# A change to a kernel

A Trainium2 kernel in raw Bass. Each change is traced through the code before it is run; then its result is given, and at the end why.

## The inputs

From the reference program:

~~~python
D_MODEL = 1024
BATCH = 1
SEQ = 1024
DEPTH = 1
DEC_BATCH = 8
DEC_SEQ = 1
PAST_LEN = 8192
PAGE_SIZE = 128
D_POOL = D_MODEL // 2
D_MLSTM = D_MODEL - D_POOL
POOL_WINDOWS = (2, 4, 8, 16)
POOL_GROUPS = len(POOL_WINDOWS)
POOL_GC = D_POOL // POOL_GROUPS
POOL_BUF = max(POOL_WINDOWS) - 1
NH = 4
DH = D_MLSTM // NH
MLSTM_CHUNK = 64
D_FF = 4 * D_MODEL
IN_DIM = D_POOL + 4 * D_MLSTM + 2 * NH
ALPHA = (2.0 * DEPTH) ** 0.25
BETA = (8.0 * DEPTH) ** -0.25
LN_EPS = 1e-5
kernel_name = "hymba_pool_mlstm_deepnorm_step"
_drawn_inputs = setup_inputs
def setup_inputs(seed: int = 0) -> dict:
    key = jax.random.key(seed)
    ks = jax.random.split(key, 24)
    nrm = jax.random.normal
    f32 = jnp.float32
    x_prompt = nrm(ks[0], (BATCH, SEQ, D_MODEL), f32)
    x_sample = nrm(ks[1], (DEC_BATCH, DEC_SEQ, D_MODEL), f32)
    state_pool = nrm(ks[2], (DEPTH, DEC_BATCH, POOL_BUF, D_POOL), f32)
    state_C = 0.5 * nrm(ks[3], (DEPTH, DEC_BATCH, NH, DH, DH), f32)
    state_n = 0.5 * nrm(ks[4], (DEPTH, DEC_BATCH, NH, DH), f32)
    state_m = nrm(ks[5], (DEPTH, DEC_BATCH, NH), f32)
    w_in = nrm(ks[6], (DEPTH, D_MODEL, IN_DIM), f32) * D_MODEL ** -0.5
    i_bias = 0.1 * nrm(ks[7], (DEPTH, NH), f32)
    f_bias = jnp.broadcast_to(jnp.linspace(3.0, 6.0, NH, dtype=f32), (DEPTH, NH)) + 0.1 * nrm(ks[8], (DEPTH, NH), f32)
    b_gate = jnp.concatenate([i_bias, f_bias], axis=-1)
    w_pool = nrm(ks[9], (DEPTH, POOL_GROUPS, POOL_GC, POOL_GC), f32) * POOL_GC ** -0.5
    pool_scale = 1.0 + 0.02 * nrm(ks[10], (DEPTH, D_POOL), f32)
    w_out = nrm(ks[11], (DEPTH, D_MODEL, D_MODEL), f32) * (D_MODEL ** -0.5) * BETA
    ln1_g = 1.0 + 0.02 * nrm(ks[12], (DEPTH, D_MODEL), f32)
    ln1_b = 0.02 * nrm(ks[13], (DEPTH, D_MODEL), f32)
    w_ff1 = nrm(ks[14], (DEPTH, D_MODEL, D_FF), f32) * D_MODEL ** -0.5
    b_ff1 = 0.02 * nrm(ks[15], (DEPTH, D_FF), f32)
    w_ff2 = nrm(ks[16], (DEPTH, D_FF, D_MODEL), f32) * (D_FF ** -0.5) * BETA
    b_ff2 = 0.02 * nrm(ks[17], (DEPTH, D_MODEL), f32)
    ln2_g = 1.0 + 0.02 * nrm(ks[18], (DEPTH, D_MODEL), f32)
    ln2_b = 0.02 * nrm(ks[19], (DEPTH, D_MODEL), f32)
    return {"x_prompt": x_prompt, "x_sample": x_sample,
            "state_pool": state_pool, "state_C": state_C, "state_n": state_n, "state_m": state_m,
            "w_in": w_in, "b_gate": b_gate, "w_pool": w_pool, "pool_scale": pool_scale,
            "w_out": w_out, "ln1_g": ln1_g, "ln1_b": ln1_b, "w_ff1": w_ff1, "b_ff1": b_ff1,
            "w_ff2": w_ff2, "b_ff2": b_ff2, "ln2_g": ln2_g, "ln2_b": ln2_b}
def setup_inputs(seed=0):
    import zlib
    import numpy as np
    out = dict(_drawn_inputs(seed))
    spreads = {}
    factors = {'pool_scale': 21.752,
     'ln1_g': 2.777,
     'b_ff1': 4.704,
     'b_ff2': 18.593,
     'ln2_g': 8.333,
     'ln2_b': 8.223,
     'ln1_b': 6.832}
    for name, (base, spread) in spreads.items():
        noise = np.random.default_rng([zlib.crc32(name.encode()), seed]).standard_normal(out[name].shape)
        drawn = base * np.exp(spread * noise) if base else spread * noise
        out[name] = jnp.asarray(drawn.astype(out[name].dtype))
    for name, factor in factors.items():
        out[name] = (out[name] * factor).astype(out[name].dtype)
    return out
~~~

## The kernel

This version passes the check below. Parts that the changes do not touch are left out, as marked.

~~~python
from contextlib import ExitStack
import concourse.bass as bass
from concourse import mybir
F32, F32R = mybir.dt.float32, mybir.dt.float32r
ACT = mybir.ActivationFunctionType
ALU = mybir.AluOpType
AX = mybir.AxisListType
P = 128
SEQ, NS = 1024, 8
D = 1024
KC = D // P
NT = SEQ + NS
# ... lines 13 to 18 left out
DFF = 4 * D
FG = 512
NG = DFF // FG
HALF = NT // 2
HB = HALF // 2
NCL = 2
NSU = DFF // 256 - NCL
NOP = 7
GROUPS = ((0, 4), (4, 4), (8, 3), (11, 3))
UW = 256
# ... lines 29 to 45 left out
def build_layer(nc, a):
    ctx = ExitStack()
    with ctx:
# ... lines 49 to 56 left out
        XROW = NT * 4
# ... lines 58 to 63 left out
        XH = at("x_hi", [P, KC, NT], o_xh, F32R)
        XL = at("x_lo", [P, KC, NT], o_xl, F32R)
        Y = at("y_acc", [P, KC, NT], o_r1)
        RAW = at("w_raw", [P, 2, KC * UW], o_raw)
        WH = at("w_hi", [P, 2, KC * UW], o_wh, F32R)
        WL = at("w_lo", [P, 2, KC * UW], o_wl, F32R)
# ... lines 70 to 75 left out
        SLOT = 22528
        o_fa = o_raw + 2 * SLOT
        SR = [at(f"s_raw{q}", [P, KC, UW], o_raw + SLOT * q) for q in range(2)]
        SRL = [at(f"s_raw_lo{q}", [P, KC, UW], o_raw + SLOT * q, F32R) for q in range(2)]
        SS = [at(f"s_sum{q}", [P, 3, 4 * P], o_raw + SLOT * q + 8192) for q in range(2)]
        SSL = [at(f"s_sum_lo{q}", [P, 3, 4 * P], o_raw + SLOT * q + 8192, F32R) for q in range(2)]
        SH = [at(f"s_hi{q}", [P, 4, 4 * P], o_raw + SLOT * q + 14336, F32R) for q in range(2)]
# ... lines 83 to 89 left out
        DR = [at(f"d_raw{x}", [P, 4, 512], o_raw + 8192 * x) for x in range(9)]
# ... lines 91 to 130 left out
        CST = put("const_T", [P, 92])
        SMALL = put("small", [P, 64])
# ... lines 133 to 138 left out
        RL = at("w_raw_lo", [P, 2, KC * UW], o_raw, F32R)
# ... lines 140 to 155 left out
        HT = at("h_unit", [P, 2, NT], o_fa)
        TMP = at("up_tmp", [P, 2, HALF], o_fa + 2 * XROW)
# ... lines 158 to 166 left out
        TL = [at(f"t{x + 2}_lo", [P, 4, HALF], o_top[x] + TOP, F32R) for x in range(3)]
        TH = [at(f"t{x + 2}_hi", [P, 4, HALF], o_top[x], F32R) for x in range(3)]
        assert o_xn + 2 * TOP <= o_end and o_raw + 9 * 8192 <= o_end
        TPH = at("tq_hi", [P, 3, 2, HB], o_r1, F32R)
        TPR = at("tq_sum", [P, 3, 2, HB], o_r1 + 6208)
        TPL = at("tq_lo", [P, 3, 2, HB], o_r1 + 6208, F32R)
        IWR = at("iw_raw", [P, 4, UW], o_r1 + 12416)
        IWRL = at("iw_raw_lo", [P, 4, UW], o_r1 + 12416, F32R)
        IWH = at("iw_hi", [P, NOP, UW], o_r1 + 4 * XROW, F32R)
        IWS = at("iw_sum", [P, 3, UW], o_r1 + 6 * XROW)
# ... lines 177 to 182 stand in the diff
        NN = at("n_nat", [P, P], R["u_nat"])
        two = [ctx.enter_context(nc.psum_tensor(f"bank{i}", [P, 2, 512], F32)) for i in range(4)]
        bank = [two[i // 2][:, i % 2, :] for i in range(8)]
        PA, PC, PD = [two[2], two[0]], two[3], two[1]
        B_, S_, T_, D_, N_ = bank[3:8]
        IN_A, IN_B = bank[6][:, 0:HB], bank[7][:, 0:HB]
# ... lines 189 to 212 left out
        sn_out, qk_in, vs_in, qC_ready = sem("sn_out"), sem("qk_in"), sem("vs_in"), sem("qC_ready")
# ... lines 214 to 223 left out
        squared, var_ready, ln_rstd = stT_read, stT_ready, colT_read
        SQ0, VAR0, RSTD0 = 2, 2, 3
        xv_ready, x1_hi, x1_lo = sem("xv_ready"), sem("x1_hi"), sem("x1_lo")
        in_done, in_copied, in_added = kvT_ready, v_ready, kw_ready
        iw_sum, iw_hi, iw_lo = P_ready, E_ready, qi_ready
# ... lines 229 to 235 stand in the diff
        up_done, up_copied, up_added = sem("up_done"), sem("up_copied"), sem("up_added")
        relu_even, relu_22, sq_even, sq_22, sq_21, t_out = (
            sem("relu_even"), sem("relu_22"), sem("sq_even"), sem("sq_22"), sem("sq_21"), sem("t_out"))
        hc_out = [sem("hc_out0"), sem("hc_out1")]
        op_out = [sem(f"op_out{x}") for x in range(NOP)]
# ... lines 241 to 244 left out
        dn_done, z_copied, dn_added, combined = sem("dn_done"), sem("z_copied"), sem("dn_added"), sem("combined")
# ... lines 246 to 258 left out
        def halves(ap):
            return ap.rearrange("p (i n) -> p i n", i=2)
        def pair_sum(pp):
            return pp[:, :, 0:HB]
        B11, T4, B21, T1, T2, T3, B22 = range(NOP)
# ... lines 264 to 299 left out
        def at_unit(j, r):
            return lambda k, c: j * (2 * k) + (k * r + c)
# ... lines 302 to 307 left out
        y_d = nc.dram_tensor("x1_d", (P, KC, NT), F32, kind="Internal").ap()
        def at_pair(j, ahead=0):
            return lambda base, k, c: j * k + (base + k * (ahead - 1) + c)
# ... lines 311 to 357 left out
        G1, B1, B2, PS, BF = 0, 8, 16, 24, 28
# ... lines 359 to 411 left out
        def _(sp):
# ... lines 413 to 491 left out
            for i in range(NCL):
                s = U_FFN + i
                sp.wait_ge(lo_done, s - 1)
                sp.dma_start(wslot(RAW, s), w1_v[:, :, UW * i:UW * (i + 1)]).then_inc(raw_in[s % 2], 16)
            def load_unit(j, r):
# ... lines 497 to 512 stand in the diff
                store(j, r, T1, HT[:, 0:1, HALF:NT])
                sp.wait_ge(t_out, n(4, 3))
                store(j, r, T2, TMP[:, 1:2, :])
            def store_last(j, r):
                n = at_unit(j, r)
                sp.wait_ge(sq_21, n(1, 1))
                store(j, r, B21, HT[:, 1:2, 0:HALF])
                sp.wait_ge(t_out, n(4, 4))
                store(j, r, T4, TU[:, 1:2, :])
            def load_w(g, x, dst):
                p0, n = GROUPS[g]
                cols = slice(512 * (x in (A21, A22)), 512 * (x in (A21, A22)) + 512)
                sp.dma_start(dst, w2q_v[:, p0:p0 + n, x in (A12, A22), cols]).then_inc(dw_in[x], 16)
            def load_h(t):
                g, i, n = op_of(t)
                p0 = GROUPS[g][0]
                sp.wait_ge(op_out[i], 16 * (p0 + n))
                sp.dma_start(h_slot(t, XLS), ops_v[i, :, p0:p0 + n, :]).then_inc(dh_in[t % 3], 16)
            sp.wait_ge(lo_done, U_FFN + 2)
            load_unit(0, 0)
            for b in range(NBLK):
                sp.wait_ge(sq_c, 4 * (b + 1))
# ... lines 535 to 553 stand in the diff
            load_w(0, A21, a21_raw(0))
            load_w(0, A22, DR[1][:, :, :])
# ... lines 556 to 562 stand in the diff
            for x in range(NOP):
                sp.wait_ge(op_out[x], 16 * NSU)
            for t in range(1, NOP * len(GROUPS)):
                g, i, _ = op_of(t)
                more = g + 1 < len(GROUPS)
                sp.wait_ge(dn_done, 4 * t)
                if 3 <= t + 2 < NOP * len(GROUPS):
# ... lines 570 to 601 left out
        def _(pool):
# ... lines 603 to 711 left out
            def load_iw(j, ahead=0):
                for r in range(2):
                    pool.dma_start(IWR[:, 2 * r:2 * r + 2, :].rearrange("p q (k n) -> p (q k) n", k=2),
                                   w1_v[:, 4:8, bass.ds(j * (2 * UW) + UW * (NCL + 2 * ahead + r), P)]).then_inc(iw_in, 16)
            pool.wait_ge(xv_ready, KC * NBLK)
            for i in range(4):
                pool.dma_start(y_d[:, 2 * i:2 * i + 2, :], Y[:, 2 * i:2 * i + 2, :]).then_inc(y_out, 16)
            pool.wait_ge(y_out, DMA0 + 64)
            pool.wait_ge(t_sum, 5)
            load_iw(1)
            b11, b12, b21, b22 = (Y[:, 4 + 2 * (x // 2):6 + 2 * (x // 2), HB * (x % 2):HB * (x % 2 + 1)] for x in range(4))
            G.tensor_tensor(T1S[:, :, :], b12, b11, ALU.subtract).then_inc(iw_sum, 1)
            pool.wait_ge(iw_sum, IS0 + 1)
            G.tensor_tensor(TPR[:, 0, :, :], b22, T1S[:, :, :], ALU.subtract).then_inc(iw_sum, 1)
            G.tensor_tensor(TPR[:, 1, :, :], b22, b12, ALU.subtract).then_inc(iw_sum, 1)
            pool.wait_ge(iw_sum, IS0 + 2)
            G.tensor_tensor(TPR[:, 2, :, :], b21, TPR[:, 0, :, :], ALU.subtract).then_inc(iw_sum, 1)
            pool.wait_ge(iw_hi, IH0 + 1)
            G.tensor_tensor(TPL[:, :, :, :], TPR[:, :, :, :], TPH[:, :, :, :].bitcast(F32), ALU.subtract).then_inc(iw_lo, 1)
            pool.wait_ge(iw_hi, IH0 + 2)
# ... lines 732 to 744 stand in the diff
            pool.wait_ge(gb_in, 32)
            for t, (t0, n) in enumerate(L2T[:8]):
                if t < N_NORMED:
                    pool.wait_ge(l2_norm, 2 * t + 2)
# ... lines 749 to 757 left out
        def _(act):
# ... lines 759 to 1053 left out
            def s_hi_12(n, r, quarters=2):
                act.wait_ge(s_in[r], n(8, 16) if r == 0 else n(8, 8))
                if quarters == 1:
                    A(SH[r][:, 0, :].rearrange("p (k n) -> p k n", n=P), SR[r][:, 0:4, 0:P], ACT.Copy).then_inc(s_hi, 1)
                    return
                A(SH[r][:, 0:2, :].rearrange("p i (k n) -> p (i k) n", n=P), SR[r][:, :, 0:P], ACT.Copy).then_inc(s_hi, 1)
            def s_hi_34(n, r):
                act.wait_ge(s_sum, n(4, 2))
                A(SH[r][:, 2:4, :], SS[r][:, 0:2, :], ACT.Copy).then_inc(s_hi, 1)
            def up_unit(j, r, first=False):
# ... lines 1064 to 1098 left out
                A(HT[:, 0, :], HT[:, 0, :], ACT.Square).then_inc(sq_even, 1)
                if r:
                    iw_hi_sums(1)
                else:
                    act.wait_ge(iw_sum, IS0 + 4)
                    A(TPH[:, :, :, :], TPR[:, :, :, :], ACT.Copy).then_inc(iw_hi, 1)
                hidden_21(n, r)
            def hidden_21(n, r):
                act.wait_ge(up_done, n(7, 7))
                act.wait_ge(op_out[B21], n(16, 0))
                A(halves(HT[:, 1, 0:HALF]), pair_sum(PA[r]), ACT.Relu, bias=SMALL[:, 5 + 2 * r:6 + 2 * r]).then_inc(up_copied, 1)
                act.wait_ge(up_copied, n(4, 4))
                A(HT[:, 1, 0:HALF], HT[:, 1, 0:HALF], ACT.Square).then_inc(sq_21, 1)
            def iw_hi_raw(j, ahead=0):
                act.wait_ge(iw_sum, at_pair(j, ahead)(IS0 + 4, 4, 3))
                A(IWH[:, 0:4, :], IWR[:, :, :], ACT.Copy).then_inc(iw_hi, 1)
# ... lines 1115 to 1129 stand in the diff
                A(HT[:, 1, HALF:NT], HT[:, 1, HALF:NT], ACT.Square).then_inc(sq_22, 1)
            def hidden_even(n, r):
# ... lines 1132 to 1188 stand in the diff
            def w_hi_part(t):
                g, i, n = op_of(t)
                if i in (0, 1, 2):
                    act.wait_ge(dw_in[(A11, A22, A12)[i]], 16 * (g + 1))
                else:
                    act.wait_ge(d_sum, 4 * g + (2, 3, 2, 4)[i - 3])
                if t == 0:
                    act.wait_ge(up_done, 7 * (NSU - 1) + 4)
                elif t < 3:
                    act.wait_ge(up_done, 7 * (NSU - 1) + 6)
                else:
                    act.wait_ge(dn_done, 4 * (t - 2))
                A(w_hi_slot(t), DR[w_home(t)][:, 0:n, :], ACT.Copy).then_inc(dw_hi, 1)
            def h_hi_part(t):
                act.wait_ge(dh_in[t % 3], 16 * (t // 3 + 1))
                if t == 1:
                    act.wait_ge(d_sum, 2)
                A(h_slot(t, XH), h_slot(t, XLS), ACT.Copy).then_inc(dh_hi, 1)
# ... lines 1207 to 1306 left out
        def _(dve):
# ... lines 1308 to 1834 left out
            def s_lo_12(n, r, quarters=2):
                dve.wait_ge(s_hi, n(5, 1))
                dve.wait_ge(s_sum, n(4, 4))
                if quarters == 1:
                    V.tensor_tensor(SRL[r][:, 0:4, 0:P], SR[r][:, 0:4, 0:P],
                                    SH[r][:, 0, :].bitcast(F32).rearrange("p (k n) -> p k n", n=P), ALU.subtract).then_inc(s_lo, 1)
                    return
                V.tensor_tensor(SRL[r][:, :, 0:P], SR[r][:, :, 0:P],
                                SH[r][:, 0:2, :].bitcast(F32).rearrange("p i (k n) -> p (i k) n", n=P), ALU.subtract).then_inc(s_lo, 1)
            def s_lo_34(n, r):
                dve.wait_ge(s_hi, n(5, 2))
                V.tensor_tensor(SSL[r][:, 0:2, :], SS[r][:, 0:2, :], SH[r][:, 2:4, :].bitcast(F32), ALU.subtract).then_inc(s_lo, 1)
            def s_lo_5(n, r):
                dve.wait_ge(s_hi, n(5, 3))
                V.tensor_tensor(SRL[r][:, 0:4, P:2 * P], SR[r][:, 0:4, P:2 * P],
                                SH[r][:, 0, :].bitcast(F32).rearrange("p (k n) -> p k n", n=P), ALU.subtract).then_inc(s_lo, 1)
            def s_lo_6(n, r):
                dve.wait_ge(s_hi, n(5, 4))
                V.tensor_tensor(SSL[r][:, 2, :], SS[r][:, 2, :], SH[r][:, 1, :].bitcast(F32), ALU.subtract).then_inc(s_lo, 1)
            def s_lo_7(n, r):
# ... lines 1855 to 1882 stand in the diff
                dve.wait_ge(up_done, n(7, 2))
                dve.wait_ge(up_copied, n(4, 1))
                dve.wait_ge(op_out[B11], n(16, 0))
                dve.wait_ge(t_out, n(4, 0))
                V.tensor_tensor(halves(HT[:, 0, 0:HALF]), halves(TMP[:, 0, :]), pair_sum(PC), ALU.add).then_inc(up_added, 1)
                s_lo_6(n, r)
# ... lines 1889 to 1891 left out
                if r:
                    iw_sums(1)
                dve.wait_ge(up_done, n(7, 5))
                dve.wait_ge(up_copied, n(4, 3))
                dve.wait_ge(op_out[B22], n(16, 0))
                V.tensor_tensor(halves(HT[:, 1, HALF:NT]), halves(TMP[:, 0, :]), pair_sum(PA[r]), ALU.add).then_inc(up_added, 1)
                s_lo_34(m, 1 - r)
                dve.wait_ge(up_done, n(7, 6))
                dve.wait_ge(up_copied, n(4, 2))
# ... lines 1901 to 1908 stand in the diff
                dve.wait_ge(sq_even, n(1, 1))
                dve.wait_ge(op_out[T3], n(16, 0))
                if first:
                    dve.wait_ge(hc_out[0], 32)
                V.tensor_tensor(TU[:, 0, :], h22, h12, ALU.subtract).then_inc(t_out, 1)
                dve.wait_ge(t_out, n(4, 1))
                V.tensor_tensor(h12, h12, h11, ALU.subtract).then_inc(t_out, 1)
                dve.wait_ge(up_added, n(3, 3))
                dve.wait_ge(t_out, n(4, 2))
                V.tensor_tensor(TMP[:, 1, :], h22, h12, ALU.subtract).then_inc(t_out, 1)
                dve.wait_ge(t_out, n(4, 3))
# ... lines 1920 to 1988 stand in the diff
                    d_sums(0, 2)
                    d_sums(0, 1)
                hidden_sums(n)
            def d_sums(g, x):
                n = GROUPS[g][1]
                a11, a22, a12, a21 = DR[0][:, 0:n, :], DR[1][:, 0:n, :], DR[5][:, 0:n, :], a21_raw(g)
                s1, s2, s4, s3 = DR[3][:, 0:n, :], DR[7][:, 0:n, :], DR[8][:, 0:n, :], DR[a21_home(g)][:, 0:n, :]
                free = {1: 4, 3: 5, 4: 7}.get(x)
                if free and g:
                    dve.wait_ge(dn_done, 4 * (NOP * (g - 1) + free))
                if x == 1:
                    dve.wait_ge(dw_in[A21], 16 * (g + 1))
                    dve.wait_ge(dw_in[A22], 16 * (g + 1))
                    if g == 0:
                        dve.wait_ge(up_done, 7 * NSU)
                    V.tensor_tensor(s1, a21, a22, ALU.add).then_inc(d_sum, 1)
# ... lines 2005 to 2035 left out
            def d_add(t, m):
# ... lines 2037 to 2039 left out
                dve.wait_ge(dn_done, 4 * t + m + 1)
                if i in Z_OF:
                    y = halves(Z[:, Z_OF[i], m, :])
                    if g == 1:
                        dve.wait_ge(z_copied, copy_no[i, m])
                    else:
# ... lines 2046 to 2051 stand in the diff
                    stt(y, y, ALPHA, pair_sum(PM[m]), ALU.mult, ALU.add).then_inc(dn_added, 1)
                else:
                    V.tensor_tensor(y, y, pair_sum(PM[m]), ALU.add).then_inc(dn_added, 1)
            def combine_first():
                dve.wait_ge(dn_added, add_no[NOP * 3 + 2, 3])
                y11 = quad(0)
                V.tensor_tensor(y11, y11, Z[:, 0, :, :], ALU.add).then_inc(combined, 1)
            def combine_t1():
                dve.wait_ge(dn_added, add_no[NOP * 3 + 3, 3])
# ... lines 2061 to 2063 left out
            def combine_t2():
                dve.wait_ge(dn_added, add_no[NOP * 3 + 4, 3])
# ... lines 2066 to 2150 left out
            s_lo_12(at_unit(0, 0), 0)
# ... lines 2152 to 2155 left out
            s_lo_34(at_unit(0, 0), 0)
# ... lines 2157 to 2163 left out
            with dve.Fori(1, NSU // 2 - 1) as j:
                up_first(j)
                up_second(j)
            up_first(NSU // 2 - 1)
# ... lines 2168 to 2174 stand in the diff
            h_lo_part(2)
            d_add(1, 2)
            d_sums(0, 3)
            d_add(1, 3)
# ... lines 2179 to 2181 left out
            for t in range(2, NOP * len(GROUPS)):
                g, i, _ = op_of(t)
                more = t + 2 < NOP * len(GROUPS)
# ... lines 2185 to 2241 left out
        def _(pe):
# ... lines 2243 to 2350 left out
            def seven(u):
# ... lines 2352 to 2354 left out
                sum_lo = lambda x: lambda k: place(WL, u, x)[:, P * k:P * (k + 1)]
                raw_lo = lambda x: lambda k: wslot(RL, u)[:, 4 * (x % 2) + k, P * (x // 2):P * (x // 2 + 1)]
                x_of = lambda half, b: (lambda k: XH[:, 4 * half + k, blk(b)], lambda k: XL[:, 4 * half + k, blk(b)])
                t_of = lambda x: (lambda k: t_at(x, False, k), lambda k: t_at(x, True, k))
                def product(b, w_hi, w_lo, xs, start, stop):
                    for k in range(4):
                        o = bank[b][:, 0:BLK]
                        mm(o, w_hi(k), xs[0](k), start and k == 0, False)
                        mm(o, w_hi(k), xs[1](k), False, False)
                        last = mm(o, w_lo(k), xs[0](k), False, stop and k == 3)
                    return last
# ... lines 2366 to 2523 left out
            def product(out, w_hi, w_lo, x_hi_, x_lo_, start, stop, n_done=1, first_half=None, second_half=None):
                for i in range(2):
                    if i and first_half is not None:
                        last.then_inc(first_half, 1)
                    if i and second_half is not None:
                        pe.wait_ge(*second_half)
                    o, ns = out[:, i, 0:HB], slice(HB * i, HB * (i + 1))
                    for k in range(4):
                        mm(o, w_hi(k), x_hi_[:, k, ns], start and k == 0, False)
                        mm(o, w_hi(k), x_lo_[:, k, ns], False, False)
                        last = mm(o, w_lo(k), x_hi_[:, k, ns], False, stop and k == 3)
                last.then_inc(up_done, n_done)
            X11, X12, X21, X22 = ((XH[:, 4 * (x // 2):4 * (x // 2) + 4, HALF * (x % 2):HALF * (x % 2 + 1)],
                                   XL[:, 4 * (x // 2):4 * (x // 2) + 4, HALF * (x % 2):HALF * (x % 2 + 1)]) for x in range(4))
            XT2, XT3, XT4 = ((TH[x][:, :, :], TL[x][:, :, :]) for x in range(3))
            def up_unit(j, r, first=False):
                n = at_unit(j, r)
                hi = lambda x: lambda k: SH[r][:, x, P * k:P * (k + 1)]
                sum_lo = lambda x: lambda k: SSL[r][:, x, P * k:P * (k + 1)]
                raw_lo = lambda x: lambda k: SRL[r][:, 4 * (x % 2) + k, P * (x // 2):P * (x // 2 + 1)]
# ... lines 2544 to 2572 left out
            def unit_parts(r):
                hi = lambda x: lambda k: SH[r][:, x, P * k:P * (k + 1)]
                sum_lo = lambda x: lambda k: SSL[r][:, x, P * k:P * (k + 1)]
                raw_lo = lambda x: lambda k: SRL[r][:, 4 * (x % 2) + k, P * (x // 2):P * (x // 2 + 1)]
                return hi, sum_lo, raw_lo
            Q11, QT1, Q21, Q22 = ((XH[:, 4 + 2 * (x // 2):6 + 2 * (x // 2), HB * (x % 2):HB * (x % 2 + 1)],
                                   XL[:, 4 + 2 * (x // 2):6 + 2 * (x // 2), HB * (x % 2):HB * (x % 2 + 1)]) for x in range(4))
            QT2, QT3, QT4 = ((TPH[:, x, :, :], TPL[:, x, :, :]) for x in range(3))
            W11, W12, WS3, W22 = ((IWH[:, x, :], IWRL[:, x, :]) for x in range(4))
            WS1, WS2, WS4 = ((IWH[:, 4 + x, :], IWSL[:, x, :]) for x in range(3))
            def inner(out, w, x, start, stop):
                for k in range(2):
                    cs = slice(P * k, P * (k + 1))
                    mm(out, w[0][:, cs], x[0][:, k, :], start and k == 0, False)
                    mm(out, w[0][:, cs], x[1][:, k, :], False, False)
                    last = mm(out, w[1][:, cs], x[0][:, k, :], False, stop and k == 1)
                last.then_inc(in_done, 1)
            def up_first(j):
                n, q = at_unit(j, 0), at_pair(j)
                hi, sum_lo, raw_lo = unit_parts(0)
# ... lines 2593 to 2603 stand in the diff
                pe.wait_ge(in_added, q(AD0, N_AD, 1))
# ... lines 2605 to 2627 stand in the diff
                pe.wait_ge(s_lo, n(5, 1))
                pe.wait_ge(up_copied, n(4, -4))
                product(PA[1], hi(0), raw_lo(0), *X11, True, False, n_done=2)
                pe.wait_ge(s_lo, n(5, 2))
                pe.wait_ge(up_added, n(3, 0))
                product(PD, hi(3), sum_lo(1), *X12, True, False)
                pe.wait_ge(up_copied, n(4, 1))
                product(PA[1], hi(2), sum_lo(0), *XT2, False, False)
                pe.wait_ge(s_lo, n(5, 4))
                pe.wait_ge(up_copied, n(4, 2))
                product(PD, hi(1), sum_lo(2), *X22, False, True)
# ... lines 2639 to 2646 stand in the diff
                pe.wait_ge(dw_lo, t + 1)
                pe.wait_ge(dh_lo, t + 1)
                for m in range(4):
                    cs = slice(P * m, P * (m + 1))
                    if t == 0:
                        if m == 1:
                            pe.wait_ge(up_added, 3 * NSU)
                        elif m == 3:
                            pe.wait_ge(up_copied, 4 * NSU)
# ... lines 2656 to 2659 left out
                    for x in range(2):
                        o, ns = PM[m][:, x, 0:HB], slice(HB * x, HB * (x + 1))
# ... lines 2662 to 2753 left out
~~~

## The check

Each version is built for the chip and then run in the instruction-level simulator with its race detector on. The run must end, and the outputs must be finite and agree with the reference within bounds. A version can fail by a data race, a semaphore race, a deadlock, NaN or inf, wrong values, a read of memory that it has not written, or a refusal by the build. The simulator fills memory that was never written with NaN and refuses most reads of bytes that still belong to an earlier tile. The race detector takes semaphore waits and drains, with what follows from them, as order. Queue order serves between TensorE's matmuls and transposes, except in the row-tile case below; on another engine it does not order a compute instruction's write after an earlier compute instruction's read, whatever the distance. It also counts as data races, when nothing orders them, two engines on one PSUM bank and 32-partition quadrant, reads included; two matmuls from different row tiles of one tiling mode into one bank and quadrant; and two Pool instructions in which different Q7 cores both read or both write the same 16 partitions, the cores being counted from each operand's start partition. A wait on an engine's compute instruction covers its earlier compute instructions. Most reads of SBUF or PSUM bytes last written under another tensor's name are refused, padding included.

## Change 1, to the kernel above

~~~diff
--- before.py
+++ after.py
@@ -177,6 +177,7 @@
         IWSL = at("iw_sum_lo", [P, 3, UW], o_r1 + 6 * XROW, F32R)
         UPB = at("up_b", [P, HALF], o_r1 + 7 * XROW)
         T1S = Y[:, 7, HALF:NT].rearrange("p (i n) -> p i n", i=2)
+        UPA = Y[:, 7, HALF:NT]
         OUT = [at(f"out{x}", [P, D], o_raw + 6 * 8192 + 4096 * x) for x in range(3)]
         GB = at("ln2_gb", [P, 2, D], o_raw + 6 * 8192 + 12288)
         UN = at("u_nat", [P, 4 * P], R["state_qC"] + 32)
@@ -229,7 +230,7 @@
         y_out, iw_in, y_in = c_in, qk_in, vs_in
         IN0 = CP0 = AD0 = IS0 = IL0 = NH * NCH // 2
         IH0, DMA0 = NH * NCH, 64
-        N_IN, N_AD, N_CP = 8, 5, 2
+        N_IN, N_AD, N_CP = 9, 6, 2
         bf_ready, sq_c = sem("bf_ready"), sem("sq_c")
         s_in, s_hi, s_sum, s_lo = [sem("s_in0"), sem("s_in1")], sem("s_hi"), sem("s_sum"), sem("s_lo")
         t_sum, t_hi, t_lo = sem("t_sum"), sem("t_hi"), sem("t_lo")
@@ -497,16 +498,19 @@
                 sp.dma_start(SR[r][:, :, :], w1_v[:, :, bass.ds(j * (2 * UW) + UW * (NCL + r), UW)]).then_inc(s_in[r], 16)
             def store(j, r, x, src):
                 sp.dma_start(ops_v[x, :, bass.ds(j * 2 + r, 1), :], src).then_inc(op_out[x], 16)
-            def store_unit(j, r):
+            def store_squares(j, r):
                 n = at_unit(j, r)
-                if j and r:
+                even_first = j > 0 and r == 0
+                if even_first:
                     sp.wait_ge(sq_even, n(1, 1))
                     store(j, r, B11, HT[:, 0:1, 0:HALF])
                 sp.wait_ge(sq_22, n(1, 1))
                 store(j, r, B22, HT[:, 1:2, HALF:NT])
-                if not (j and r):
+                if not even_first:
                     sp.wait_ge(sq_even, n(1, 1))
                     store(j, r, B11, HT[:, 0:1, 0:HALF])
+            def store_sums(j, r):
+                n = at_unit(j, r)
                 sp.wait_ge(t_out, n(4, 1))
                 store(j, r, T3, TU[:, 0:1, :])
                 sp.wait_ge(t_out, n(4, 2))
@@ -535,19 +539,22 @@
                 sp.dma_start(hs_v[:, 0:4, blk(b)], hc(b)).then_inc(hc_out[b % 2], 16)
             sp.wait_ge(gemm_done, N_OUT + 12)
             load_unit(0, 1)
-            store_unit(0, 0)
+            store_squares(0, 0)
             for j in range(1, NSU // 2):
                 sp.wait_ge(up_done, j * 14 - 7)
                 load_unit(j, 0)
+                store_sums(j - 1, 0)
                 store_last(j - 1, 0)
-                store_unit(j - 1, 1)
+                store_squares(j - 1, 1)
                 sp.wait_ge(up_done, j * 14)
                 load_unit(j, 1)
+                store_sums(j - 1, 1)
                 store_last(j - 1, 1)
-                store_unit(j, 0)
+                store_squares(j, 0)
             u0 = 7 * (NSU - 1)
             sp.wait_ge(up_done, u0)
             load_w(0, A11, DR[0][:, :, :])
+            store_sums(NSU // 2 - 1, 0)
             store_last(NSU // 2 - 1, 0)
             sp.wait_ge(up_done, u0 + 2)
             load_h(0)
@@ -556,7 +563,8 @@
             load_h(1)
             sp.wait_ge(up_done, u0 + 4)
             load_h(2)
-            store_unit(NSU // 2 - 1, 1)
+            store_squares(NSU // 2 - 1, 1)
+            store_sums(NSU // 2 - 1, 1)
             sp.wait_ge(up_done, u0 + 7)
             load_w(0, A12, DR[5][:, :, :])
             store_last(NSU // 2 - 1, 1)
@@ -732,13 +740,16 @@
             pool.wait_ge(up_done, NOP + 2)
             G.tensor_tensor(XL[:, 4:6, HB:HALF], T1S[:, :, :], XH[:, 4:6, HB:HALF].bitcast(F32), ALU.subtract).then_inc(iw_lo, 1)
             with pool.Fori(1, NSU // 2 - 1) as j:
-                pool.wait_ge(in_done, at_pair(j)(IN0, N_IN, 7))
+                pool.wait_ge(in_done, at_pair(j)(IN0, N_IN, 8))
                 load_iw(j, 1)
-            pool.wait_ge(in_done, at_pair(NSU // 2 - 1)(IN0, N_IN, 7))
-            for i in range(3):
-                pool.dma_start(Y[:, 2 * i:2 * i + 2, :], y_d[:, 2 * i:2 * i + 2, :]).then_inc(y_in, 16)
-            pool.wait_ge(up_added, 3 * (NSU - 1) + 1)
-            pool.dma_start(Y[:, 6:8, :], y_d[:, 6:8, :]).then_inc(y_in, 16)
+            pool.wait_ge(in_done, at_pair(NSU // 2 - 1)(IN0, N_IN, 8))
+            pool.wait_ge(up_done, NOP * NSU)
+            for n_done, i in ((0, 2), (4, 0), (8, 1), (8, 3)):
+                if n_done:
+                    pool.wait_ge(dn_done, n_done)
+                    pool.wait_ge(y_in, DMA0 + (16 if i == 0 else 32))
+                rows, cols = slice(4 * (i // 2), 4 * (i // 2) + 4), slice(HALF * (i % 2), HALF * (i % 2 + 1))
+                pool.dma_start(Y[:, rows, cols], y_d[:, rows, cols]).then_inc(y_in, 16)
             pool.wait_ge(dn_done, 4 * NOP * len(GROUPS))
             for i, name in enumerate(("ln2_g", "ln2_b")):
                 pool.dma_start(GB[:, i, :], a[name][0:1, :].to_broadcast([P, D])).then_inc(gb_in, 16)
@@ -1115,15 +1126,6 @@
             def iw_hi_sums(j, ahead=0):
                 act.wait_ge(iw_sum, at_pair(j, ahead)(IS0 + 4, 4, 4))
                 A(IWH[:, 4:7, :], IWS[:, :, :], ACT.Copy).then_inc(iw_hi, 1)
-            def up_start(j, r, n):
-                A(SMALL[:, 4 + 2 * r:6 + 2 * r], CST[:, bass.ds(j * 4 + (BF + 2 * NCL + 2 * r), 2)], ACT.Copy).then_inc(bf_ready, 1)
-                act.wait_ge(up_done, n(7, 1))
-                act.wait_ge(up_added, n(3, 0))
-                A(halves(TMP[:, 0, :]), pair_sum(PA[r]), ACT.Copy).then_inc(up_copied, 1)
-                act.wait_ge(s_sum, n(4, 3))
-                A(SH[r][:, 0, :].rearrange("p (k n) -> p k n", n=P), SR[r][:, 0:4, P:2 * P], ACT.Copy).then_inc(s_hi, 1)
-                act.wait_ge(s_sum, n(4, 4))
-                A(SH[r][:, 1, :], SS[r][:, 2, :], ACT.Copy).then_inc(s_hi, 1)
             def hidden_22(n, r):
                 A(HT[:, 1, HALF:NT], HT[:, 1, HALF:NT], ACT.Relu, bias=SMALL[:, 5 + 2 * r:6 + 2 * r]).then_inc(relu_22, 1)
                 act.wait_ge(relu_22, n(1, 1))
@@ -1132,57 +1134,56 @@
                 A(HT[:, 0, :], HT[:, 0, :], ACT.Relu, bias=SMALL[:, 4 + 2 * r:5 + 2 * r]).then_inc(relu_even, 1)
                 act.wait_ge(relu_even, n(1, 1))
                 A(HT[:, 0, :], HT[:, 0, :], ACT.Square).then_inc(sq_even, 1)
-            def up_first(j):
-                n, m, q, r = at_unit(j, 0), at_unit(j, 1), at_pair(j), 0
-                up_start(j, r, n)
+            def up_start(j, r, n):
+                A(SMALL[:, 4 + 2 * r:6 + 2 * r], CST[:, bass.ds(j * 4 + (BF + 2 * NCL + 2 * r), 2)], ACT.Copy).then_inc(bf_ready, 1)
+                act.wait_ge(up_done, n(7, 1))
+                act.wait_ge(up_added, n(3, -2))
+                act.wait_ge(iw_lo, IL0 + 2)
+                A(halves(UPA), pair_sum(PA[r]), ACT.Copy).then_inc(up_copied, 1)
+                act.wait_ge(s_sum, n(4, 3))
+                A(SH[r][:, 0, :].rearrange("p (k n) -> p k n", n=P), SR[r][:, 0:4, P:2 * P], ACT.Copy).then_inc(s_hi, 1)
+                act.wait_ge(s_sum, n(4, 4))
+                A(SH[r][:, 1, :], SS[r][:, 2, :], ACT.Copy).then_inc(s_hi, 1)
                 act.wait_ge(up_done, n(7, 3))
-                act.wait_ge(op_out[T2], n(16, 0))
-                act.wait_ge(t_out, n(4, 0))
-                A(halves(TMP[:, 1, :]), pair_sum(PA[r]), ACT.Copy).then_inc(up_copied, 1)
-                A(SH[r][:, 2, :].rearrange("p (k n) -> p k n", n=P), SR[r][:, 4:8, P:2 * P], ACT.Copy).then_inc(s_hi, 1)
-                act.wait_ge(in_done, q(IN0, N_IN, 4))
-                act.wait_ge(up_added, n(3, -2))
-                A(UPB[:, HB:HALF], IN_B, ACT.Copy).then_inc(in_copied, 1)
-                s_hi_12(m, 1, 1)
-                act.wait_ge(up_done, n(7, 4))
-                act.wait_ge(up_added, n(3, 1))
-                A(halves(TMP[:, 0, :]), pair_sum(PD), ACT.Copy).then_inc(up_copied, 1)
-                s_hi_34(m, 1)
-                act.wait_ge(bf_ready, n(1, 1))
-                act.wait_ge(up_added, n(3, 2))
-                hidden_22(n, r)
-                act.wait_ge(up_added, n(3, 3))
-                act.wait_ge(in_added, q(AD0, N_AD, 4))
-                hidden_even(n, r)
-                act.wait_ge(in_done, q(IN0, N_IN, 7))
-                A(UPB[:, 0:HB], IN_A, ACT.Copy).then_inc(in_copied, 1)
-                hidden_21(n, r)
-            def up_second(j, last=False):
-                n, m, r = at_unit(j, 1), at_unit(j, 2), 1
-                up_start(j, r, n)
-                act.wait_ge(up_done, n(7, 3))
-                act.wait_ge(up_added, n(3, 1))
+                act.wait_ge(up_added, n(3, 0))
                 A(halves(TMP[:, 0, :]), pair_sum(PD), ACT.Copy).then_inc(up_copied, 1)
                 act.wait_ge(up_done, n(7, 4))
                 act.wait_ge(op_out[T2], n(16, 0))
                 act.wait_ge(t_out, n(4, 0))
                 A(halves(TMP[:, 1, :]), pair_sum(PA[r]), ACT.Copy).then_inc(up_copied, 1)
                 A(SH[r][:, 2, :].rearrange("p (k n) -> p k n", n=P), SR[r][:, 4:8, P:2 * P], ACT.Copy).then_inc(s_hi, 1)
+            def up_first(j):
+                n, m, q, r = at_unit(j, 0), at_unit(j, 1), at_pair(j), 0
+                up_start(j, r, n)
+                act.wait_ge(in_done, q(IN0, N_IN, 4))
+                A(UPB[:, HB:HALF], IN_B, ACT.Copy).then_inc(in_copied, 1)
+                s_hi_12(m, 1, 1)
+                s_hi_34(m, 1)
+                act.wait_ge(bf_ready, n(1, 1))
+                act.wait_ge(up_added, n(3, 2))
+                act.wait_ge(in_added, q(AD0, N_AD, 3))
+                hidden_even(n, r)
+                act.wait_ge(up_added, n(3, 3))
+                hidden_22(n, r)
+                act.wait_ge(in_done, q(IN0, N_IN, 8))
+                A(UPB[:, 0:HB], IN_A, ACT.Copy).then_inc(in_copied, 1)
+                hidden_21(n, r)
+            def up_second(j, last=False):
+                n, m, r = at_unit(j, 1), at_unit(j, 2), 1
+                up_start(j, r, n)
                 if not last:
+                    iw_hi_raw(j, 1)
+                    iw_hi_sums(j, 1)
                     s_hi_12(m, 0, 1)
-                    iw_hi_raw(j, 1)
+                    s_hi_34(m, 0)
                 else:
                     w_hi_part(0)
+                    h_hi_part(0)
                 act.wait_ge(bf_ready, n(1, 1))
                 act.wait_ge(up_added, n(3, 2))
+                hidden_22(n, r)
+                act.wait_ge(up_added, n(3, 3))
                 hidden_even(n, r)
-                if not last:
-                    s_hi_34(m, 0)
-                    iw_hi_sums(j, 1)
-                else:
-                    h_hi_part(0)
-                act.wait_ge(up_added, n(3, 3))
-                hidden_22(n, r)
                 if last:
                     w_hi_part(1)
                 hidden_21(n, r)
@@ -1855,28 +1856,6 @@
                 dve.wait_ge(s_hi, n(5, 5))
                 V.tensor_tensor(SRL[r][:, 4:8, P:2 * P], SR[r][:, 4:8, P:2 * P],
                                 SH[r][:, 2, :].bitcast(F32).rearrange("p (k n) -> p k n", n=P), ALU.subtract).then_inc(s_lo, 1)
-            def iw_sums(j, ahead=0):
-                q = at_pair(j, ahead)
-                if ahead == 0:
-                    dve.wait_ge(iw_sum, IS0 + 4)
-                dve.wait_ge(iw_in, q(DMA0, 32, 32))
-                a11, a12, a21, a22 = (IWR[:, x, :] for x in range(4))
-                s1, s2, s4 = (IWS[:, x, :] for x in range(3))
-                V.tensor_tensor(s1, a21, a22, ALU.add).then_inc(iw_sum, 1)
-                dve.wait_ge(iw_sum, q(IS0 + 4, 4, 1))
-                V.tensor_tensor(s2, s1, a11, ALU.subtract).then_inc(iw_sum, 1)
-                V.tensor_tensor(a21, a11, a21, ALU.subtract).then_inc(iw_sum, 1)
-                dve.wait_ge(iw_sum, q(IS0 + 4, 4, 2))
-                V.tensor_tensor(s4, a12, s2, ALU.subtract).then_inc(iw_sum, 1)
-            def iw_los(j, ahead=0):
-                q = at_pair(j, ahead)
-                if ahead == 0:
-                    dve.wait_ge(iw_lo, IL0 + 2)
-                dve.wait_ge(iw_sum, q(IS0 + 4, 4, 4))
-                dve.wait_ge(iw_hi, q(IH0 + 2, 2, 1))
-                V.tensor_tensor(IWRL[:, :, :], IWR[:, :, :], IWH[:, 0:4, :].bitcast(F32), ALU.subtract).then_inc(iw_lo, 1)
-                dve.wait_ge(iw_hi, q(IH0 + 2, 2, 2))
-                V.tensor_tensor(IWSL[:, :, :], IWS[:, :, :], IWH[:, 4:7, :].bitcast(F32), ALU.subtract).then_inc(iw_lo, 1)
             def up_unit(j, r, first=False):
                 n, m = at_unit(j, r), at_unit(j, r + 1)
                 s_lo_5(n, r)
@@ -1901,8 +1880,6 @@
                 dve.wait_ge(op_out[T1], n(16, 0))
                 V.tensor_tensor(halves(HT[:, 0, HALF:NT]), halves(TMP[:, 1, :]), pair_sum(PD), ALU.add).then_inc(up_added, 1)
                 hidden_sums(n, first)
-                if r:
-                    iw_los(1)
             def hidden_sums(n, first=False):
                 h11, h12, h21, h22 = HT[:, 0, 0:HALF], HT[:, 0, HALF:NT], HT[:, 1, 0:HALF], HT[:, 1, HALF:NT]
                 dve.wait_ge(sq_22, n(1, 1))
@@ -1920,69 +1897,86 @@
                 dve.wait_ge(sq_21, n(1, 1))
                 dve.wait_ge(op_out[T4], n(16, 0))
                 V.tensor_tensor(TU[:, 1, :], h21, TMP[:, 1, :], ALU.subtract).then_inc(t_out, 1)
+            def iw_sums(j, ahead=0):
+                q = at_pair(j, ahead)
+                dve.wait_ge(iw_sum, IS0 + 4)
+                dve.wait_ge(iw_in, q(DMA0, 32, 32))
+                a11, a12, a21, a22 = (IWR[:, x, :] for x in range(4))
+                s1, s2, s4 = (IWS[:, x, :] for x in range(3))
+                V.tensor_tensor(s1, a21, a22, ALU.add).then_inc(iw_sum, 1)
+                dve.wait_ge(iw_sum, q(IS0 + 4, 4, 1))
+                V.tensor_tensor(s2, s1, a11, ALU.subtract).then_inc(iw_sum, 1)
+                V.tensor_tensor(a21, a11, a21, ALU.subtract).then_inc(iw_sum, 1)
+                dve.wait_ge(iw_sum, q(IS0 + 4, 4, 2))
+                V.tensor_tensor(s4, a12, s2, ALU.subtract).then_inc(iw_sum, 1)
+            def iw_los(j):
+                q = at_pair(j)
+                dve.wait_ge(iw_sum, q(IS0 + 4, 4, 4))
+                dve.wait_ge(iw_lo, q(IL0 + 2, 2, 0))
+                dve.wait_ge(iw_hi, q(IH0 + 2, 2, 1))
+                V.tensor_tensor(IWRL[:, :, :], IWR[:, :, :], IWH[:, 0:4, :].bitcast(F32), ALU.subtract).then_inc(iw_lo, 1)
+                dve.wait_ge(iw_hi, q(IH0 + 2, 2, 2))
+                V.tensor_tensor(IWSL[:, :, :], IWS[:, :, :], IWH[:, 4:7, :].bitcast(F32), ALU.subtract).then_inc(iw_lo, 1)
+            def hidden_12(n):
+                dve.wait_ge(up_done, n(7, 5))
+                dve.wait_ge(up_copied, n(4, 3))
+                dve.wait_ge(op_out[T1], n(16, 0))
+                V.tensor_tensor(halves(HT[:, 0, HALF:NT]), halves(TMP[:, 1, :]), pair_sum(PD), ALU.add).then_inc(up_added, 1)
+            def hidden_22(n, r, n_half):
+                dve.wait_ge(up_copied, n(4, 2))
+                dve.wait_ge(op_out[B22], n(16, 0))
+                dve.wait_ge(in_done, n_half)
+                V.tensor_tensor(HT[:, 1, HALF:HALF + HB], TMP[:, 0, 0:HB], PA[r][:, 0, 0:HB], ALU.add).then_inc(in_added, 1)
+                dve.wait_ge(up_done, n(7, 6))
+                V.tensor_tensor(HT[:, 1, HALF + HB:NT], TMP[:, 0, HB:HALF], PA[r][:, 1, 0:HB], ALU.add).then_inc(up_added, 1)
             def up_first(j):
                 n, m, q = at_unit(j, 0), at_unit(j, 1), at_pair(j)
                 h11a, h11b = HT[:, 0, 0:HB], HT[:, 0, HB:HALF]
+                iw_los(j)
                 s_lo_5(n, 0)
+                s_lo_6(n, 0)
                 dve.wait_ge(in_done, q(IN0, N_IN, 1))
                 dve.wait_ge(up_copied, n(4, 1))
                 dve.wait_ge(op_out[B11], n(16, 0))
                 dve.wait_ge(t_out, n(4, 0))
-                V.tensor_tensor(h11a, TMP[:, 0, 0:HB], IN_A, ALU.add).then_inc(in_added, 1)
+                V.tensor_tensor(h11a, UPA[:, 0:HB], IN_A, ALU.add).then_inc(in_added, 1)
                 dve.wait_ge(in_done, q(IN0, N_IN, 2))
                 dve.wait_ge(in_added, q(AD0, N_AD, 1))
                 V.tensor_tensor(h11a, h11a, IN_B, ALU.add).then_inc(in_added, 1)
-                s_lo_6(n, 0)
                 s_sums(m, 1)
                 dve.wait_ge(in_done, q(IN0, N_IN, 3))
-                V.tensor_tensor(h11b, TMP[:, 0, HB:HALF], IN_A, ALU.add).then_inc(up_added, 1)
+                V.tensor_tensor(h11b, UPA[:, HB:HALF], IN_A, ALU.add).then_inc(up_added, 1)
                 s_lo_7(n, 0)
                 s_lo_12(m, 1, 1)
+                hidden_12(n)
                 dve.wait_ge(in_done, q(IN0, N_IN, 5))
+                dve.wait_ge(up_added, n(3, 1))
+                V.tensor_tensor(h11b, h11b, IN_B, ALU.add).then_inc(in_added, 1)
+                dve.wait_ge(in_done, q(IN0, N_IN, 6))
                 dve.wait_ge(in_copied, q(CP0, N_CP, 1))
                 V.tensor_tensor(UPB[:, HB:HALF], UPB[:, HB:HALF], IN_A, ALU.add).then_inc(in_added, 1)
-                dve.wait_ge(up_done, n(7, 5))
-                dve.wait_ge(up_copied, n(4, 3))
-                dve.wait_ge(op_out[B22], n(16, 0))
-                V.tensor_tensor(halves(HT[:, 1, HALF:NT]), halves(TMP[:, 0, :]), pair_sum(PA[0]), ALU.add).then_inc(up_added, 1)
-                dve.wait_ge(in_done, q(IN0, N_IN, 6))
-                dve.wait_ge(up_added, n(3, 1))
-                V.tensor_tensor(h11b, h11b, IN_B, ALU.add).then_inc(in_added, 1)
+                hidden_22(n, 0, q(IN0, N_IN, 7))
                 s_lo_34(m, 1)
-                dve.wait_ge(up_done, n(7, 6))
-                dve.wait_ge(up_copied, n(4, 2))
-                dve.wait_ge(op_out[T1], n(16, 0))
-                V.tensor_tensor(halves(HT[:, 0, HALF:NT]), halves(TMP[:, 1, :]), pair_sum(PD), ALU.add).then_inc(up_added, 1)
                 hidden_sums(n)
             def up_second(j, last=False):
                 n, m, q = at_unit(j, 1), at_unit(j, 2), at_pair(j)
                 s_lo_5(n, 1)
                 dve.wait_ge(up_copied, n(4, 1))
                 dve.wait_ge(in_copied, q(CP0, N_CP, 2))
-                dve.wait_ge(in_added, q(AD0, N_AD, 3))
+                dve.wait_ge(in_added, q(AD0, N_AD, 4))
                 dve.wait_ge(op_out[B11], n(16, 0))
                 dve.wait_ge(t_out, n(4, 0))
-                V.tensor_tensor(HT[:, 0, 0:HALF], TMP[:, 0, :], UPB[:, :], ALU.add).then_inc(up_added, 1)
+                V.tensor_tensor(HT[:, 0, 0:HALF], UPA, UPB[:, :], ALU.add).then_inc(up_added, 1)
                 s_lo_6(n, 1)
                 if not last:
+                    iw_sums(j, 1)
                     s_sums(m, 0)
                 s_lo_7(n, 1)
+                hidden_22(n, 1, q(IN0, N_IN, 9))
+                hidden_12(n)
                 if not last:
                     s_lo_12(m, 0, 1)
-                    iw_sums(j, 1)
-                dve.wait_ge(up_done, n(7, 5))
-                dve.wait_ge(up_copied, n(4, 3))
-                dve.wait_ge(op_out[T1], n(16, 0))
-                V.tensor_tensor(halves(HT[:, 0, HALF:NT]), halves(TMP[:, 1, :]), pair_sum(PD), ALU.add).then_inc(up_added, 1)
-                dve.wait_ge(up_copied, n(4, 2))
-                dve.wait_ge(op_out[B22], n(16, 0))
-                dve.wait_ge(in_done, q(IN0, N_IN, 8))
-                V.tensor_tensor(HT[:, 1, HALF:HALF + HB], TMP[:, 0, 0:HB], PA[1][:, 0, 0:HB], ALU.add).then_inc(in_added, 1)
-                dve.wait_ge(up_done, n(7, 6))
-                V.tensor_tensor(HT[:, 1, HALF + HB:NT], TMP[:, 0, HB:HALF], PA[1][:, 1, 0:HB], ALU.add).then_inc(up_added, 1)
-                if not last:
                     s_lo_34(m, 0)
-                    iw_los(j, 1)
                 else:
                     w_lo_part(0)
                     h_lo_part(0)
@@ -2046,6 +2040,8 @@
                         dve.wait_ge(dn_added, add_no[t - NOP, m])
                 else:
                     y = halves(quad(Y_OF[i], m))
+                    if g == 0 and m == 0:
+                        dve.wait_ge(y_in, DMA0 + {T4: 16, B21: 32, B22: 64}[i])
                     if g:
                         dve.wait_ge(dn_added, add_no[t - NOP, m])
                 if g == 0:
@@ -2168,7 +2164,6 @@
             up_second(NSU // 2 - 1, last=True)
             w_lo_part(1)
             h_lo_part(1)
-            dve.wait_ge(y_in, DMA0 + 64)
             d_add(1, 0)
             w_lo_part(2)
             d_add(1, 1)
@@ -2593,11 +2588,12 @@
                 pe.wait_ge(s_lo, n(5, 1))
                 pe.wait_ge(up_copied, n(4, -4))
                 product(PA[0], hi(0), raw_lo(0), *X11, True, False, n_done=2)
-                pe.wait_ge(up_added, n(3, -2))
+                pe.wait_ge(s_lo, n(5, 2))
+                pe.wait_ge(up_added, n(3, 0))
+                product(PD, hi(3), sum_lo(1), *X12, True, False)
                 pe.wait_ge(iw_lo, q(IL0 + 2, 2, 1))
                 inner(IN_A, W11, Q11, True, False)
                 inner(IN_B, W12, Q21, True, True)
-                pe.wait_ge(s_lo, n(5, 2))
                 pe.wait_ge(up_copied, n(4, 1))
                 product(PA[0], hi(2), sum_lo(0), *XT2, False, False)
                 pe.wait_ge(iw_lo, q(IL0 + 2, 2, 2))
@@ -2605,23 +2601,20 @@
                 inner(IN_A, WS2, QT2, False, False)
                 pe.wait_ge(in_added, q(AD0, N_AD, 2))
                 inner(IN_B, WS1, QT1, True, False)
-                pe.wait_ge(up_added, n(3, 0))
-                product(PD, hi(3), sum_lo(1), *X12, True, False)
+                pe.wait_ge(s_lo, n(5, 4))
+                pe.wait_ge(up_copied, n(4, 2))
+                product(PD, hi(1), sum_lo(2), *X22, False, True)
+                pe.wait_ge(in_copied, q(CP0, N_CP, 1))
+                inner(IN_B, WS4, Q22, False, True)
                 pe.wait_ge(up_added, n(3, 1))
                 inner(IN_A, WS3, QT3, False, False)
-                pe.wait_ge(s_lo, n(5, 3))
-                pe.wait_ge(up_copied, n(4, 2))
-                product(PA[0], hi(0), raw_lo(2), *XT3, False, False)
-                pe.wait_ge(in_copied, q(CP0, N_CP, 1))
-                inner(IN_B, WS4, Q22, False, True)
-                pe.wait_ge(s_lo, n(5, 4))
                 pe.wait_ge(up_copied, n(4, 3))
-                product(PD, hi(1), sum_lo(2), *X22, False, True)
-                pe.wait_ge(in_added, q(AD0, N_AD, 3))
+                product(PA[0], hi(0), raw_lo(2), *XT3, False, False, first_half=in_done)
+                pe.wait_ge(in_added, q(AD0, N_AD, 4))
                 inner(IN_A, W22, QT4, False, True)
                 pe.wait_ge(s_lo, n(5, 5))
-                pe.wait_ge(up_added, n(3, 2))
-                product(PA[0], hi(2), raw_lo(3), *XT4, False, True)
+                pe.wait_ge(in_added, q(AD0, N_AD, 5))
+                product(PA[0], hi(2), raw_lo(3), *XT4, False, True, second_half=(up_added, n(3, 3)))
             def up_second(j):
                 n, q = at_unit(j, 1), at_pair(j)
                 hi, sum_lo, raw_lo = unit_parts(1)
@@ -2639,8 +2632,8 @@
                 pe.wait_ge(up_copied, n(4, 3))
                 product(PA[1], hi(0), raw_lo(2), *XT3, False, False, first_half=in_done)
                 pe.wait_ge(s_lo, n(5, 5))
-                pe.wait_ge(in_added, q(AD0, N_AD, 5))
-                product(PA[1], hi(2), raw_lo(3), *XT4, False, True, second_half=(up_added, n(3, 3)))
+                pe.wait_ge(in_added, q(AD0, N_AD, 6))
+                product(PA[1], hi(2), raw_lo(3), *XT4, False, True, second_half=(up_added, n(3, 2)))
             def down_op(t):
                 g, i, nk = op_of(t)
                 w_hi, w_lo, h_hi_, h_lo_ = w_hi_slot(t), w_lo_slot(t), h_slot(t, XH), h_slot(t, XL)
~~~

### Trace

1. The diff, in order.
 - `UPA` names `Y[:, 7, HALF:NT]`, the bytes of `T1S`; `N_IN, N_AD` become 9, 6.
 - SP: `store_unit` splits into `store_squares` and `store_sums`; the sums move behind the next `load_unit`.
 - Pool: `load_iw` waits `in_done` 8; `Y` reloads by quadrants after `up_done` NOP*NSU and `dn_done` 4, 8, 8.
 - ACT: one `up_start` for both units; `UPA` takes copy 1, `TMP[:, 0]` copy 2, `TMP[:, 1]` copy 3.
 - DVE: `hidden_12`, `hidden_22`; `iw_los` moves to the head of `up_first`; `y_in` waits move into `d_add`.
 - PE: `up_first` is reordered, with the half handshake on `PA[0]`.

2. `in_done` in `up_first`: W11 1, W12 2, WS2 3, WS1 4, WS4 5, WS3 6, XT3's first half 7, W22 8. `up_second` adds 9 through `first_half=in_done`. This is nine per pair, as `N_IN` says. `in_added`: h11a 1, h11a 2, h11b 3, UPB 4, half of h22 5, the second unit's half 6. This equals `N_AD`.

3. `up_done` in `up_first`: `n_done=2` gives 2, PD X12 3, PA XT2 4, PD X22 5, PA XT3 6, PA XT4 7. ACT copies PA at 1 (in effect 2), PD at 3 and PA at 4. Is a bank overwritten during a copy? XT2 waits `up_copied` 1, X22 waits 2, XT3 waits 3. Each write follows its copy. `hidden_12` takes PD at 5 with copy 3; `hidden_22` takes PA with copy 2. The sums pair correctly.

4. Does `hidden_22` meet PE in a PA bank? PA[0] is banks 4 and 5. The first half reads bank 4 after `in_done` 7, while XT3 writes bank 5. XT4's first half waits `in_added` 5; its second waits `up_added` 3. DVE's second read waits `up_done` 6 and raises `up_added` 3 in `up_first`, where the order is h11b, h12, h22. In `up_second` the order is h11, h22, h12, and PE there waits `n(3, 2)`. Both match. The Trainium skill counts a collision per bank and quadrant, so reading one bank while the other is written is clean.

5. Banks 6 and 7. `IN_A` receives WS2 after `in_added` 1 (h11a read), WS3 after `up_added` 1 (h11b read), W22 after `in_added` 4 (UPB read). `IN_B` receives WS1 after `in_added` 2 and WS4 after `in_copied` 1. h11b's later read of `IN_B` waits `in_done` 5. The next pair's W11 follows `up_added n(3, 0)`; the preceding unit's first add waited `in_copied` 2, so ACT's read of `IN_A` has ended.

6. `UPA` bytes: is `T1S` still read? ACT waits `iw_lo` IL0+2, and the second `iw_lo` is Pool's last read of `T1S`. From unit to unit ACT waits `up_added n(3, -2)`, the preceding unit's first add; in `up_first` that is h11b, issued after h11a on DVE and after DVE's own `in_added` waits. `UPB` is row 7, columns 0:HALF, at 7*XROW; `UPA` is the other half of that row, so they do not overlap. Reads of `UPA` follow writes under the name of `Y`.

7. `TMP[:, 0]` is overwritten after `up_added n(3, 0)`, which covers all three earlier adds. `TMP[:, 1]` waits `op_out[T2]` and `t_out n(4, 0)`. The block that loses `up_added n(3, -2)` before the copy into `UPB` keeps the stronger `n(3, 0)` from `up_start`.

8. Could ACT and DVE wait on each other? `up_first`, j=1: DVE runs `iw_los(1)`, whose `iw_hi` comes from `up_unit` r=1. `s_lo_5` and `s_lo_6` need `s_hi` 3 and 4, which ACT gives after `up_done` 2. `s_lo_7` needs `s_hi` 5, after `up_done` 4, which PE reaches with `up_copied` 1. `s_lo_12(m)` needs ACT past `in_done` 4, which needs `in_added` 2, already given. `hidden_even` needs `up_added` 2 and `in_added` 3. No cycle appears. `up_second`: ACT's `iw_hi_raw` needs `iw_sums`, which DVE issues after `s_lo_6`; `s_hi_34(m)` needs `s_sums`, next on DVE; `hidden_22` follows. No cycle there.

9. `s_hi` stays in order 1 to 5 per unit: 3, 4, 5 in `up_start`, then the next unit's 1, 2. `SH[r][:, 2]` is rewritten after `up_done` 4, when XT2 has used it.

10. SP. At j: wait j*14-7, load (j,0), sums and last of (j-1,0), squares of (j-1,1); wait j*14, load (j,1), sums and last of (j-1,1), squares of (j,0). Does a consumer need a store stuck behind a wait? Unit (j,0) needs `op_out[T1]` and `[T2]` of (j-1,1), stored after `up_done` j*14, already reached. `even_first` holds for j>0, r=0, as the new ACT order gives; r=1 issues B22 first. At the end, u0 = 91: the sums and last of unit 12 are ready from `up_first(6)`, then `load_h(0)` at 93. ACT's earlier `h_hi_part(0)` waits `dh_in`, and `w_hi_part(0)` already waits `up_done` 95. Later stores of unit 13 are not needed for it.

11. `load_iw`, j=1..5, fills pairs 2..6. W22, the last reader of `IWRL`, is `in_done` 8. `iw_sums(j, 1)` rewrites `IWS` after `iw_in`, hence after `in_done` 8. In `iw_los`, `q(IL0 + 2, 2, 0)` at j=1 is IL0+2, keeping Pool's increments before DVE's.

12. Reload of `Y`. Row-half 2 goes first, after `up_done` 98: PE has finished with `IWH` and `IWSL`, and `up_added` before XT4 covers `UPB`. Quadrant 0 waits `dn_done` 4 and `y_in` 16; quadrants 1 and 3 wait `dn_done` 8 and `y_in` 32. Can DVE's 16 or 32 be met by a wrong DMA? Each later DMA waits for the former total, so no; 64 needs both last ones. T4 waits 16, B21 32, B22 64; `combine_first` after t=3*7+2 uses `quad(0)`, fitting B21 and 32. The lines for `Y_OF` are left out; T4 with quadrant 2 agrees with the Strassen layout. `dn_done` 4 and 8 come from operations 0 and 1, and `d_add` of t=2 needs 9, so Pool is not held up. `UPA` lies in quadrant 3, loaded last.

13. Does ACT's `up_unit` call the altered `up_start`? Its 35 lines are left out; its printed part writes the Relu and Square steps inline, and DVE's `up_unit` still expects the old copies. Nothing printed shows a call.

14. No fault was found. The riskiest new access is DVE's read of `PA[r][:, 0]` beside PE; `in_done` 7 and 9 with `in_added` 5 and 6 close it. The forecast is a pass, with the omitted `up_unit` and `Y_OF` lines as the remaining doubt.

Verdict before the run: it passes the check (chance of passing: 84 in 100).

### Result

The version passed the check. It also gave the right result on a Trainium2 chip.

## Why change 1 passed

A near version failed with a semaphore race:

~~~text
SemaphoreRace: DVE (I-3706) waits for semaphore $159 vs_in >= 80, which can be met by Pool (I-880) (incremented it to 80) and also by Pool (I-882) (incremented it to 96): on hardware the wait may pass after either.
~~~

From that version to this one:

~~~diff
--- before.py
+++ after.py
@@ -748,4 +748,5 @@
                 if n_done:
                     pool.wait_ge(dn_done, n_done)
+                    pool.wait_ge(y_in, DMA0 + (16 if i == 0 else 32))
                 rows, cols = slice(4 * (i // 2), 4 * (i // 2) + 4), slice(HALF * (i % 2), HALF * (i % 2 + 1))
                 pool.dma_start(Y[:, rows, cols], y_d[:, rows, cols]).then_inc(y_in, 16)
~~~

The easiest place to break is the reload of `Y`. The old kernel had one consumer wait, `dve.wait_ge(y_in, DMA0 + 64)`, which only the completion of all four DMAs could meet. The change lets `d_add` wait for partial totals on the same semaphore: 64+16 = 80 for `T4`, 96 for `B21`, 128 for `B22`.

The line `pool.wait_ge(y_in, DMA0 + (16 if i == 0 else 32))` keeps them sound. Quadrant 0 is issued only after 80, so 80 means quadrant 2 has landed. Quadrants 1 and 3 are issued only after 96, so 96 means the first two. 128 needs all four.

The near version lacked that line. Its remaining `dn_done` wait orders a DMA behind matmuls, not behind the earlier DMA, so two could be in flight. The message shows it: the DVE wait for 80 could be met by I-880 or, at 96, by I-882; likely these are the loads of quadrants 2 and 0. The message gives the rule that decides the near case. The Trainium skill's DMA page adds that two DMAs in flight on one semaphore can fill a count before the first has landed, so the hazard is real on trn2; no chip run of the near version is shown.

The trace in hindsight. The forecast was right. Step 12 decided it: it asked whether a 16 or 32 could be met by the wrong DMA and closed that with the added Pool wait. Its words "Each later DMA waits for the former total" are false for quadrant 3: it waits 64+32 = 96, while the total after quadrant 1 is 112. Quadrants 1 and 3 may overlap; this is harmless because no wait asks for 112. The `Y_OF` match in step 12 and the `up_unit` call in step 13 rested on left-out lines; the pass and the right result on the chip settle those doubts for this version. Step 13 also says that the printed part of ACT's `up_unit` writes "the Relu and Square steps inline"; only the Square on `HT[:, 0, :]` is printed there, followed by a call of `hidden_21`.

To carry over. When a wait for the full total of several DMAs on one semaphore is split into waits for partial totals, check that each DMA which could raise the count past a waited value is issued only after that value has been reached.
